# A change to a kernel

A Trainium2 kernel in raw Bass. Each change is traced through the code before it is run; then its result is given, and at the end why.

## The inputs

From the reference program:

~~~python
D_MODEL = 2048
BATCH = 1
SEQ = 512
DEPTH = 1
DEC_BATCH = 8
DEC_SEQ = 1
PAST_LEN = 4096
PAGE_SIZE = 128
GLA_HEADS = 4
GLA_KEY_W = D_MODEL // 2
GLA_VAL_W = D_MODEL
GLA_DK = GLA_KEY_W // GLA_HEADS
GLA_DV = GLA_VAL_W // GLA_HEADS
GLA_RANK = 16
GLA_GATE_NORM = 16.0
GLA_CHUNK = 64
GMLP_W = D_MODEL // 2
GMLP_GROUPS = 4
GMLP_DG = GMLP_W // GMLP_GROUPS
GMLP_CHUNK = 128
N_MEM = 256
XA_HEADS = 4
XA_W = D_MODEL // 2
XA_DH = XA_W // XA_HEADS
N_BRANCH = 3
PEER_HEADS = 8
PEER_KEY_DIM = 256
PEER_HALF = PEER_KEY_DIM // 2
N_KEYS = 128
N_EXPERTS = N_KEYS * N_KEYS
PEER_TOPK = 16
PEER_BLOCK = 128
EPS = 1e-6
IN_SIZES = (GLA_KEY_W, GLA_KEY_W, GLA_VAL_W, GLA_VAL_W, GLA_RANK, GMLP_W, GMLP_W, XA_W, N_BRANCH * D_MODEL)
IN_COLS = GLA_KEY_W * 2 + GLA_VAL_W * 2 + GLA_RANK + GMLP_W * 2 + XA_W + N_BRANCH * D_MODEL
kernel_name = "hybrid_gla_gmlp_peer_decode_step"
~~~

The reference program's inputs, by name, type and shape:

~~~text
x_prompt: float32 [1, 512, 2048]
x_sample: float32 [8, 1, 2048]
mem_prompt: float32 [1, 256, 2048]
state_gla: float32 [1, 8, 4, 256, 512]
cache_mem_k: float32 [1, 8, 256, 4, 256]
cache_mem_v: float32 [1, 8, 256, 4, 256]
norm_mix_g: float32 [1, 2048]
w_in: float32 [1, 2048, 15376]
b_gate: float32 [1, 6144]
w_alpha_up: float32 [1, 16, 1024]
b_alpha: float32 [1, 1024]
gla_norm_g: float32 [1, 2048]
gmlp_ln_g: float32 [1, 1024]
gmlp_ln_b: float32 [1, 1024]
gmlp_w_s: float32 [1, 4, 128, 128]
gmlp_b_s: float32 [1, 4, 128]
mem_norm_g: float32 [1, 2048]
w_mem_kv: float32 [1, 2048, 2048]
w_br_gla: float32 [1, 2048, 2048]
w_br_gmlp: float32 [1, 1024, 2048]
w_br_xattn: float32 [1, 1024, 2048]
w_out: float32 [1, 2048, 2048]
norm_ffn_g: float32 [1, 2048]
peer_w_q: float32 [1, 2048, 2048]
peer_sub_k1: float32 [1, 8, 128, 128]
peer_sub_k2: float32 [1, 8, 128, 128]
peer_u: float32 [1, 16384, 2048]
peer_v: float32 [1, 16384, 2048]
norm_final_g: float32 [2048]
~~~

## The kernel

This version passes the check below. Parts that the changes do not touch are left out, as marked.

~~~python
from contextlib import ExitStack
from dataclasses import dataclass
import numpy as np
import concourse.bass as bass
from concourse import mybir
from concourse.alu_op_type import AluOpType as ALU
ACT = mybir.ActivationFunctionType
AX = mybir.AxisListType
F32 = mybir.dt.float32
F32R = mybir.dt.float32r
U32 = mybir.dt.uint32
P = 128
D = 2048
KT = D // P
TP = 512
TS = 8
TN = TP + TS
MEM = 256
EPS = 1e-6
HEADS = 4
# ... lines 21 to 23 left out
CH = 128
NCH = TP // CH
SUB = 32
GATE_NORM = 16.0
# ... lines 28 to 41 left out
GP = 2 * CH
WA = GP + TS
WB = GP
# ... lines 45 to 47 left out
N_XQ = 16
N_Q = N_XQ + 8
N_K = N_Q + 8
N_V = N_K + 8
N_LOW = N_V + 16
N_GU = N_LOW + 1
N_GV = N_GU + 8
N_R = N_GV + 8
N_G = N_R + 16
N_BA = N_G + 48
N_BC = N_BA + 16
N_BB = N_BC + 8
N_OUT = N_BB + 8
N_WQ = N_OUT + 16
N_END = N_WQ + 16
N_U0 = N_R + 12
N_UNITS = N_U0 + 4 * TS
# ... lines 65 to 68 left out
def outputs_before(n):
    return n + max(0, min(n, N_OUT) - N_BC)
# ... lines 71 to 91 left out
def mixer_kernel(nc, ins, outs):
    ctx = ExitStack()
    with ctx:
        def sb(name, shape, dt, at):
            return nc.alloc_sbuf_tensor_at("sb_" + name, shape, dt, offset=SBUF0 + at)
        def sem(name):
            return ctx.enter_context(nc.semaphore(name))
        def dram(name, shape):
            return nc.dram_tensor("dram_" + name, shape, F32).ap()
        ident = sb("ident", [P, P], F32, 0)
        ones = sb("ones", [P, P], F32, 512)
# ... lines 103 to 108 left out
        small = sb("small", [P, 64], F32, 2688)
# ... lines 110 to 114 left out
        R_RAW = 9344
        raw = sb("raw", [P, 3, D], F32, R_RAW)
        R_M = R_RAW + 3 * 8192
        R_SM = R_M + 97792
        R_P = R_SM + 3808
# ... lines 120 to 149 left out
        low = sb("low", [RANK, GP], F32, R_M + 94720)
        keep = sb("keep", [P, GP], F32, R_M + 96768)
        states = [sb(f"states{i}", [P, 2, DV], F32, R_M + 33280 + 4096 * i) for i in range(2)]
# ... lines 153 to 159 stand in the diff
        vs = sb("vs", [P, KT, TS], F32, R_SM + 512)
        es = sb("es", [P, 8, TS], F32, R_SM + 1024)
# ... lines 162 to 167 left out
        qes = sb("qes", [P, 8, TS], F32, R_P + 66560)
        qks = sb("qks", [P, 8, TS], F32, R_P + 66816)
        qk = sb("qk", [P, HEADS, TS], F32, R_P + 67072)
# ... lines 171 to 174 left out
        xqs = sb("xqs", [P, 8, TS], F32, R_SM + 3040)
        rs = bra[:, :, GP:WA]
        merged = sb("merged", [P, KT, WA], F32, R_M + 33280)
        xq = sb("xq", [P, 8, GP], F32, R_M + 50176)
        kvt = sb("kvt", [P, 16, MEM], F32, R_M + 58624)
        vmem = sb("vmem", [P, 2, 1024], F32, R_M + 66816)
# ... lines 181 to 193 stand in the diff
        vn = sb("vn", [P, 2, 1024], F32, R_M + 75264)
        gated = sb("gated", [P, 2, 8, CH], F32, R_M + 83456)
# ... lines 196 to 252 left out
        gfin = sb("gfin", [P, D], F32, R_RAW + 16384)
        squares = sb("squares", [P, D], F32, R_RAW + 8192)
        htok2 = sb("htok2", [TS, D], F32, R_RAW)
# ... lines 256 to 262 stand in the diff
        sc_dram = dram("sc", [2 * P, D])
        a_dram = dram("a", [P, NK, P])
# ... lines 265 to 274 left out
        out_ready = sem("out_ready")
# ... lines 276 to 284 left out
        normed = sem("normed")
        act_hi = sem("act_hi")
# ... lines 287 to 307 stand in the diff
        gv_loaded = sem("gv_loaded")
        gu_loaded = sem("gu_loaded")
# ... lines 310 to 322 left out
        chunk_loaded = sem("chunk_loaded")
# ... lines 324 to 333 left out
        rows_turned = sem("rows_turned")
        rows_tok = sem("rows_tok")
# ... lines 336 to 339 left out
        o_normed = sem("o_normed")
# ... lines 341 to 343 left out
        state_done = sem("state_done")
# ... lines 345 to 348 left out
        st_out = [sem(f"st_out{i}") for i in range(2)]
# ... lines 350 to 356 left out
        samples_loaded = sem("samples_loaded")
# ... lines 358 to 369 left out
        pool_made = sem("pool_made")
# ... lines 371 to 414 left out
        def split_lo(dve, n, slot):
            dve.wait_ge(hi_ready, n + 1)
            nc.vector.tensor_tensor(split[:, slot, 1, :], raw[:, slot, :], split[:, slot, 0, :],
                                    ALU.subtract).then_inc(lo_ready, 1)
# ... lines 419 to 446 left out
        def load_b(sp, k):
            if k >= len(BLOCKS_B):
                return
# ... lines 450 to 456 stand in the diff
        def bank_b(q):
# ... lines 458 to 471 left out
        def seg_loop(eng, n0, n1, body):
            if n1 - n0 == 1 or n0 == 0:
                k = 1 if n1 - n0 == 1 else 2
                for n in range(n0, n0 + k):
                    body(n, n % 2, (n - n % 2) // 2)
                n0 += k
            assert (n1 - n0) % 2 == 0
            if n0 < n1:
                with eng.Fori(0, (n1 - n0) // 2) as i:
                    for b in range(2):
                        n = n0 + b
                        body(i * 2 + n, n % 2, i + (n - n % 2) // 2)
# ... lines 484 to 489 left out
        def with_units(n0):
            return N_U0 <= n0 < N_UNITS
        def sp_samples_first(sp):
            sp.wait_ge(z_stored[0], 16 * ((N_GU + 1) // 2))
# ... lines 494 to 500 stand in the diff
                sp.dma_start(states[h][:], state_of(ins["state"], 0, h)).then_inc(st_in[h], 16)
# ... lines 502 to 516 stand in the diff
            unit = n - N_U0
            sp.wait_ge(st_done, unit + 1)
            sp.dma_start(state_of(outs["gla_s"], s, h), states[h % 2][:]).then_inc(st_out[h % 2], 16)
            sp.wait_ge(st_read, unit + 1)
            if h == HEADS - 1 and not last:
                sp.dma_start(vrow[:], row_of(v_dram, s + 1)).then_inc(vrow_loaded, 16)
                sp.dma_start(qrow[:], row_of(q_dram, s + 1)).then_inc(vrow_loaded, 16)
            if h < 2 or not last:
                k = bass.ds(s * HEADS + (h + 2), 1)
                sp.dma_start(states_t[h % 2][:], ins["stateT"][k].rearrange("a p j d -> p (a j) d")).then_inc(st_in[h % 2], 16)
                src = ins["state"].rearrange("s h k v -> (s h) k v")[k].rearrange("a (k p) v -> p (a k) v", p=P)
                sp.wait_ge(st_out[h % 2], s * 32 + 16 * (h // 2 + 1))
                sp.dma_start(states[h % 2][:], src).then_inc(st_in[h % 2], 16)
        def act_samples_start(act):
# ... lines 531 to 538 left out
            for b in range(4):
                last = nc.scalar.activation(v8[:, b * 512:(b + 1) * 512], psum[0:TS, 6 + b % 2, :], ACT.Copy)
                if b == 1:
                    last.then_inc(rows_tok, 1)
                    act.wait_ge(rows_turned, 2)
            last.then_inc(rows_tok, 1)
            act.wait_ge(gx_ready, 2)
            nc.scalar.activation(es[:], gxs[:], ACT.Exp, scale=1.0 / GATE_NORM)
# ... lines 547 to 553 stand in the diff
                act.drain()
            act.wait_ge(st_in[h % 2], s * 64 + 32 * (h // 2 + 1))
            for dt in range(2):
                last = nc.scalar.activation(states[h % 2][:, dt, :], states[h % 2][:, dt, :], ACT.Copy,
                                            scale=es_cur[:, 2 * h + dt, :])
            last.then_inc(st_scaled, 1)
        def dve_samples_first(dve):
# ... lines 561 to 567 stand in the diff
            nc.vector.scalar_tensor_tensor(out=gxs[:], in0=gxs[:], scalar=0.0, in1=gys[:], op0=ALU.min,
                                           op1=ALU.subtract).then_inc(gx_ready, 1)
        def dve_samples_products(dve):
            dve.wait_ge(es_ready, 1)
            nc.vector.tensor_tensor(qes[:], qs[:], es[:], ALU.mult)
# ... lines 573 to 580 stand in the diff
        def dve_samples_done(dve):
            dve.drain()
            nc.vector.tensor_tensor(os_[:], os_[:], qkv[:], ALU.add).then_inc(os_ready, 1)
# ... lines 584 to 603 left out
        def pe_samples_first(pe):
            pe.wait_ge(low_loaded, 32)
            for f in range(8):
                last = nc.tensor.matmul(psum[:, 4, f * TS:(f + 1) * TS], w_up[:, f * P:(f + 1) * P], low_s[:],
# ... lines 608 to 614 stand in the diff
                last = nc.tensor.transpose(psum[0:TS, 6 + (f // 4) % 2, (f % 4) * P:(f % 4 + 1) * P], vs[:, f, :], ident[:])
            last.then_inc(rows_turned, 1)
# ... lines 617 to 626 stand in the diff
            pool.drain()
            nc.gpsimd.affine_select(out=ident[:], in_=ident[:], pattern=[[-1, P]], compare_op=ALU.not_equal,
# ... lines 629 to 631 left out
        def sp_phase0(sp):
            sp.dma_start(memx[:], ins["memT"]).then_inc(mem_loaded, 16)
# ... lines 634 to 639 left out
        def sp_project(sp):
            for n0, n1, func, ntok in PLAIN:
# ... lines 642 to 647 left out
                def body(n, slot, u, ntok=ntok):
                    load_block(sp, n + 2, slot)
                    sp.wait_ge(evac_done, n + 1)
                    dst = z[bass.ds(n, 1), :, 0:ntok].rearrange("a p t -> (a p) t")
                    sp.dma_start(dst, zst2[:, slot, 0:ntok]).then_inc(z_stored[slot], 16)
                if with_units(n0):
                    def both(n, slot, u, s, h, last=n1 == N_UNITS, body=body):
                        body(n, slot, u)
# ... lines 656 to 663 stand in the diff
            act.wait_ge(mem_loaded, 16)
# ... lines 665 to 667 left out
            nc.scalar.activation(rstd[:, 0:MEM], ssum[:, 0:MEM], ACT.Sqrt).then_inc(root_out, 1)
            act.wait_ge(normed, 1)
            nc.scalar.activation(memr[:, 0], memx[:], ACT.Copy).then_inc(act_hi, 1)
# ... lines 671 to 695 left out
        def act_project(act):
            for n0, n1, func, ntok in PLAIN:
# ... lines 698 to 701 left out
                def body(n, slot, u, s=None, h=None, func=func, ntok=ntok, n0=n0):
                    split_hi(act, n + 1, 1 - slot, u + 1 + slot, n)
                    if func == ACT.Sigmoid:
                        nc.scalar.activation(bcur[:, slot:slot + 1], pcols[:, bass.ds(n + (C_BG - N_G), 1)], ACT.Copy)
                        act.drain()
                    if h is not None:
                        act_unit(act, n, s, h)
                    act.wait_ge(out_ready, n + 1)
                    if not isinstance(n, int) or n >= 2:
                        act.wait_ge(z_stored[slot], u * 16)
                    bias = bcur[:, slot:slot + 1] if func == ACT.Sigmoid else 0.0
                    w = min(ntok, WA)
                    last = nc.scalar.activation(zst2[:, slot, 0:w], pair_of(slot, w), func, bias=bias)
                    if ntok == WZ:
                        last = nc.scalar.activation(zst2[:, slot, WA:WZ], psum[:, 2 * slot + 1, 0:WB], func, bias=bias)
                    last.then_inc(evac_done, 1)
                    if n0 == 0:
                        act_norm_x(act, n)
                if n0 == 0:
                    for n in range(n1):
# ... lines 722 to 727 stand in the diff
            nc.vector.memset(ones[:], 1.0).then_inc(const_made, 1)
            split_lo(dve, 0, 0)
            dve.wait_ge(const_loaded, 16)
            dve.wait_ge(squares_ready, 1)
            nc.vector.tensor_reduce(ssum[:, 0:MEM], sqm[:].rearrange("p k t -> p t k"), AX.X, ALU.add).then_inc(sums_ready, 1)
            dve.wait_ge(spread_ready, 1)
            nc.vector.tensor_scalar(ssum[:, 0:MEM], psum[:, 4, 0:MEM], 1.0 / D, EPS, ALU.mult, ALU.add).then_inc(root_in, 1)
# ... lines 735 to 790 left out
        def dve_project(dve):
            for n0, n1, func, ntok in PLAIN:
# ... lines 793 to 797 left out
                    def body(n, slot, u, s, h):
                        split_lo(dve, n + 1, 1 - slot)
                        dve_unit(dve, n, s, h)
                    unit_loop(dve, n0, n1, body)
                else:
                    if n0 == N_GV:
                        dve_samples_first(dve)
                    if n0 == N_R:
# ... lines 806 to 815 stand in the diff
            pe.wait_ge(sums_ready, 1)
            nc.tensor.matmul(psum[:, 4, 0:MEM], ones[:], ssum[:, 0:MEM], start=True, stop=True).then_inc(spread_ready, 1)
            pe.wait_ge(act_hi, 1)
            pe.wait_ge(act_lo, 1)
        def pe_spread(pe, reduced, w):
            pe.wait_ge(sums_ready, reduced)
            nc.tensor.matmul(psum[:, 4, 0:w], ones[:], ssum[:, 0:w], start=True, stop=True).then_inc(spread_ready, 1)
        def pe_project(pe):
            for n0, n1, func, ntok in PLAIN:
                def body(n, slot, u, ntok=ntok):
                    pe.wait_ge(hi_ready, n + 1)
                    pe.wait_ge(lo_ready, n + 1)
                    if not isinstance(n, int) or n >= 2:
                        pe.wait_ge(evac_done, n - 1)
                    if ntok == MEM:
                        last = products(pe, slot, of_mem, range(KT), 0, 2 * slot, MEM)
                    else:
                        last = products(pe, slot, of_a, range(KT), 0, 2 * slot, WA)
                    if ntok == WZ:
                        last = products(pe, slot, of_b, range(KT), 0, 2 * slot + 1, WB)
                    last.then_inc(out_ready, 1)
# ... lines 837 to 850 left out
                if n0 == N_R:
                    pe_samples_turn(pe, 1)
# ... lines 853 to 858 stand in the diff
            return (n - N_XQ) % 4
        Z_B = tuple(Z_A[k] + len(range(k, N_R - N_XQ, 4)) for k in range(4))
# ... lines 861 to 886 left out
            return slice(c % 2 * CH, (c % 2 + 1) * CH)
# ... lines 888 to 893 stand in the diff
                sp.dma_start(state[:], state_dram[:]).then_inc(rc_loaded, 16)
            load_chunk(sp, g.c0, ((qc, N_Q, 8), (kc, N_K, 8)), chunk_loaded)
            sp.dma_start(bra[:, :, 0:g.w], z[N_R:N_G, :, g.z0:g.z0 + g.w].rearrange("n p t -> p n t")).then_inc(rc_loaded, 16)
# ... lines 897 to 905 left out
            dst = outs["gla_p"].rearrange("h (k p) v -> p (h k) v", p=P) if g.b else state_dram[:]
# ... lines 907 to 994 left out
        def act_gla(act, g):
# ... lines 996 to 1011 left out
            def sub_exps(c, i):
                act.wait_ge(sub_in, 4 * c + i + 1)
                nc.scalar.activation(qi[:, i % 2], qi[:, i % 2], ACT.Exp, scale=1.0 / GATE_NORM)
                nc.scalar.activation(ki[:, i % 2, :, 0:rows_of(i)], ki[:, i % 2, :, 0:rows_of(i)], ACT.Exp,
                                     scale=1.0 / GATE_NORM).then_inc(sub_exp, 1)
# ... lines 1017 to 1022 left out
            for c in chunks(g):
                if c > g.c0:
                    act.wait_ge(qe_ready, c + 1)
                    act.wait_ge(state_done, c)
                nc.scalar.activation(eb[:], bcum[:, :, cols(c)], ACT.Exp, scale=1.0 / GATE_NORM).then_inc(eb_ready, 1)
                sub_exps(c, 2)
# ... lines 1029 to 1035 stand in the diff
                if c + 1 < g.c0 + 2:
                    exps_ahead(c + 1)
# ... lines 1038 to 1042 left out
        def dve_gla(dve, g, beside=lambda k: None):
# ... lines 1044 to 1120 left out
            for c in chunks(g):
# ... lines 1122 to 1156 left out
                nc.vector.tensor_scalar(norm_a[:], psum[:, 7, :].rearrange("p (h t) -> p h t", h=HEADS), 1.0 / DV, EPS,
                                        ALU.mult, ALU.add).then_inc(root_in, 1)
# ... lines 1159 to 1162 left out
                v4 = vc[:].rearrange("p (h j) t -> p h j t", h=HEADS)
                nc.vector.tensor_tensor(v4, psum[:, 0:4, :].rearrange("p h (j t) -> p h j t", j=4),
# ... lines 1165 to 1203 stand in the diff
                if h >= 2:
                    pe.wait_ge(att_exp, h0 + h)
# ... lines 1206 to 1210 left out
                last.then_inc(att_scores, 1)
            def values(h, dt, mt):
                if g.b:
# ... lines 1214 to 1268 stand in the diff
                for mt in range(2):
                    for tt in range(2):
                        last = nc.tensor.transpose(psum[:, 4 + mt, tt * P:(tt + 1) * P],
                                                   prob[:, h % 2, tt, mt * P:(mt + 1) * P], ident[:])
# ... lines 1273 to 1279 stand in the diff
                elif h > 0:
                    pe.wait_ge(br_hi, BR_A + h)
                for dt in range(2):
                    for mt in range(2):
                        last = nc.tensor.matmul(psum[:, 6 + dt, 0:GP], values(h, dt, mt), probt[:, h % 2, mt, :],
# ... lines 1285 to 1298 stand in the diff
                    act.wait_ge(att_turned, one + h - 1)
                for tt in range(2):
                    c = 16 + 16 * (h % 2) + tt
                    last = nc.scalar.activation(prob[:, h % 2, tt, :], psum[:, 2 * (h % 2), tt * MEM:(tt + 1) * MEM],
                                                ACT.Exp, bias=small[:, c:c + 1], scale=1.0 / 16,
                                                accum_out=small[:, c + 8:c + 9])
                last.then_inc(att_exp, 1)
            exps(0)
# ... lines 1307 to 1321 stand in the diff
                if h + 2 < HEADS:
                    exps(h + 2)
                act.wait_ge(att_out, g.h0 + h + 1)
                dst = brb[:, 2 * h:2 * h + 2, :] if g.b else br2[:, 0, 2 * h:2 * h + 2, 0:GP]
                nc.scalar.activation(dst, psum[:, 6:8, 0:GP], ACT.Copy).then_inc(br_hi, 1)
# ... lines 1327 to 1354 stand in the diff
                dve.drain()
                nc.vector.tensor_scalar(small[:, c:c + 2], small[:, c + 4:c + 6], 1.0 / 16, None,
                                        ALU.mult).then_inc(att_max, 1)
            def divide(h):
                c = 16 + 16 * (h % 2)
                dve.wait_ge(att_exp, one + h + 1)
                nc.vector.reciprocal(small[:, c + 8:c + 10], small[:, c + 8:c + 10])
                dve.drain()
                nc.vector.tensor_tensor(prob[:, h % 2], prob[:, h % 2],
                                        small[:, c + 8:c + 10].unsqueeze(2).to_broadcast([P, 2, MEM]),
                                        ALU.mult).then_inc(att_prob, 1)
            maxima(0)
            maxima(1)
            beside(1)
            divide(0)
# ... lines 1370 to 1379 stand in the diff
                    maxima(h + 2)
                    beside(1)
                    divide(h + 2)
                if g.samples:
                    dve.wait_ge(br_hi, h + 2)
# ... lines 1385 to 1398 left out
        def sp_merge(sp, n0, n1, gates=(True, True)):
            def body(n, slot, u, outs_):
                load_block(sp, n + 2, slot)
                for m, pair, _, _, _ in outs_:
                    sp.wait_ge(evac_done, m + 1)
                    if gates[slot]:
                        load_gate(sp, m + 2, pair)
            merge_loop(sp, n0, n1, body)
        def act_merge(act, n0, n1):
            def body(n, slot, u, outs_):
                split_hi(act, n + 1, 1 - slot, u + 1 + slot, outs_[0][0])
            merge_loop(act, n0, n1, body)
        def dve_merge(dve, n0, n1, first):
            def body(n, slot, u, outs_):
                split_lo(dve, n + 1, 1 - slot)
                for m, pair, _, j, use in outs_:
                    dve.wait_ge(out_ready, m + 1)
                    dve.wait_ge(gate_landed[pair], (use + 1) * 16)
                    at = merged[:, bass.ds(j, 1), :].rearrange("p a t -> p (a t)")
                    dst = at if first else zst[:, pair, :]
                    nc.vector.tensor_tensor(dst, pair_of(pair), gt[:, pair, :], ALU.mult).then_inc(evac_done, 1)
                    if not first:
                        dve.drain()
                        nc.vector.tensor_tensor(at, at, zst[:, pair, :], ALU.add)
            merge_loop(dve, n0, n1, body)
        def pe_merge(pe, n0, n1, acts, kts, ready=None):
            def body(n, slot, u, outs_, ready=None):
                pe.wait_ge(hi_ready, n + 1)
                pe.wait_ge(lo_ready, n + 1)
                for m, pair, w0, _, _ in outs_:
                    pe.wait_ge(evac_done, m - 1)
                    products(pe, slot, acts, kts, w0, 2 * pair, WA, ready=ready).then_inc(out_ready, 1)
# ... lines 1431 to 1653 left out
            def body(n, slot, u, m, j):
                split_hi(act, n + 1, 1 - slot, u + 1 + slot, m)
                act.wait_ge(out_ready, m + 1)
                nc.scalar.activation(pq[:, bass.ds(j, 1), :].rearrange("p a t -> p (a t)"), pair_of(slot),
                                     ACT.Copy).then_inc(evac_done, 1)
# ... lines 1659 to 1682 left out
            def body(n, slot, u, m, j):
                split_lo(dve, n + 1, 1 - slot)
                dve.wait_ge(out_ready, m + 1)
                at = x1[:, bass.ds(j, 1), :].rearrange("p a t -> p (a t)")
                nc.vector.tensor_tensor(at, pair_of(slot), at, ALU.add).then_inc(evac_done, 1)
                dve.drain()
                nc.vector.tensor_tensor(sq2[:], at, at, ALU.mult)
                dve.drain()
                nc.vector.tensor_tensor(ssum[:], ssum[:], sq2[:], ALU.add)
# ... lines 1692 to 1727 left out
            def body(n, slot, u, m, j, ready=None):
                pe.wait_ge(hi_ready, n + 1)
                pe.wait_ge(lo_ready, n + 1)
                pe.wait_ge(evac_done, m - 1)
                products(pe, slot, of_a, range(KT), 0, 2 * slot, WA, ready=ready).then_inc(out_ready, 1)
# ... lines 1733 to 2509 left out
        def _(pool):
# ... lines 2511 to 2517 stand in the diff
        return np.asarray(inputs[name])
# ... lines 2519 to 2538 left out
    x = np.concatenate([a("x_prompt")[0, 0:GP], a("x_sample")[:, 0], a("x_prompt")[0, GP:TP]])
    return {
# ... lines 2541 to 2548 stand in the diff
        "b_spat": a("gmlp_b_s").reshape(1, HEADS * CH),
        "w_first": np.ascontiguousarray(a("gmlp_w_s")[0, :, 0, 0]),
# ... lines 2551 to 2561 left out
def kernel(**inputs):
# ... lines 2563 to 2566 left out
    ins = {k[3:]: nc.dram_tensor(k, v.shape, mybir.dt.from_np(v.dtype), kind="ExternalInput").ap() for k, v in arrays.items()}
    outs = {k: nc.dram_tensor(f"out_{k}", shape, F32, kind="ExternalOutput").ap() for k, shape in _OUTS}
# ... lines 2569 to 2575 left out
~~~

## The check

Each version is built for the chip and then run in the instruction-level simulator with its race detector on. The run must end, and the outputs must be finite and agree with the reference within bounds. A version can fail by a data race, a semaphore race, a deadlock, NaN or inf, wrong values, a read of memory that it has not written, or a refusal by the build. The simulator fills memory that was never written with NaN and refuses most reads of bytes that still belong to an earlier tile.

## Change 1, to the kernel above

~~~diff
--- before.py
+++ after.py
@@ -153,7 +153,7 @@
         vrow = sb("vrow", [P, D], F32, R_M + 41472)
         states_t = [sb(f"states_t{i}", [P, 4, DK], F32, R_M + 49664 + 4096 * i) for i in range(2)]
         qrow = sb("qrow", [P, 1024], F32, R_M + 57856)
-        q8 = sb("q8", [TS, 1024], F32, R_M + 66048)
+        q8 = sb("q8", [TS, D], F32, R_M + 66048)
         v8 = sb("v8", [TS, D], F32, R_M + 86528)
         qs = sb("qs", [P, 8, TS], F32, R_SM)
         ks = sb("ks", [P, 8, TS], F32, R_SM + 256)
@@ -181,13 +181,14 @@
         kvtok = sb("kvtok", [P, 2, 2048], F32, R_M)
         br2 = sb("br2", [P, 2, 8, WA], F32R, R_M + 16384)
         brb = sb("brb", [P, 8, WB], F32, R_M + 16384)
-        qmask = sb("qmask", [P, 2, 32 * 32], F32, R_M + 75008)
         prob_s = sb("prob_s", [32, MEM], F32, R_M + 83200)
         prob = sb("prob", [P, 2, 2, MEM], F32, R_M + 84224)
         probt = sb("probt", [P, 2, 2, GP], F32, R_M + 88320)
-        cache = [sb(f"cache{i}", [P, 8 * MEM], F32, at) for i, at in
-                 enumerate([R_RAW + 16384, R_P + 66560] + [R_P + 32768 + 8192 * k for k in range(4)])]
+        cache = [sb(f"cache{i}", [P, 8 * MEM], F32, R_M + at) for i, at in enumerate((33280, 41472, 49664, 66048))]
         CACHES = len(cache)
+        att_rows = [sb(f"att_rows{i}", [P, HEADS * MEM], F32, R_M + 74240 + 4096 * i) for i in range(2)]
+        scores_s = sb("scores_s", [P, 2, TS * HEADS], F32, R_M + 82432)
+        att_s = sb("att_s", [P, 8, TS], F32, R_P + 67776)
         gv = sb("gv", [P, 8, WA], F32, R_M + 50176)
         gu = sb("gu", [P, 8, WA], F32, R_M + 58624)
         lnrow = sb("lnrow", [P, 2, 1024], F32, R_M + 67072)
@@ -256,7 +257,8 @@
         psum = ctx.enter_context(nc.psum_tensor("psum", [P, 8, 512], F32))
         z = dram("z", [N_BA, P, WZ])
         v_dram = dram("v", [TS, D])
-        q_dram = dram("q", [TS, 1024])
+        q_dram = dram("q", [TS, D])
+        prob_dram = dram("prob", [TS * HEADS, MEM])
         state_dram = dram("state", [P, 8, DV])
         x1_dram = dram("x1", [TN, D])
         h2_dram = dram("h2", [P + TS, D])
@@ -287,21 +289,20 @@
         act_lo = sem("act_lo")
         gate_landed = [sem("gate_landed0"), sem("gate_landed1")]
         xq_loaded = sem("xq_loaded")
+        att_row = [sem("att_row0"), sem("att_row1")]
         kvt_loaded = sem("kvt_loaded")
         cache_landed = [sem(f"cache_landed{i}") for i in range(CACHES)]
         cache_used = sem("cache_used")
-        qm_ready = sem("qm_ready")
         att_scores = sem("att_scores")
         att_max = sem("att_max")
         att_exp = sem("att_exp")
         att_prob = sem("att_prob")
         att_turned = sem("att_turned")
+        prob_stored = sem("prob_stored")
         att_probt = sem("att_probt")
         att_out = sem("att_out")
-        samp_copied = sem("samp_copied")
-        samp_turned = sem("samp_turned")
-        krows_turned = sem("krows_turned")
-        krows_tok = sem("krows_tok")
+        kv_turned = sem("kv_turned")
+        kv_tok = sem("kv_tok")
         out_stored = sem("out_stored")
         br_hi = sem("br_hi")
         br_lo = sem("br_lo")
@@ -450,7 +451,6 @@
             if k < 3:
                 sp.wait_ge(hi_ready, N_END)
                 sp.wait_ge(lo_ready, N_END)
-                sp.wait_ge(cache_used, 2 * TS)
             else:
                 sp.wait_ge(out_ready, out_b(BLOCKS_B[k - 3] + 1))
             sp.dma_start(raw[:, k % 3, :], ins["wstream"][BLOCKS_B[k]]).then_inc(raw_landed[k % 3], 16)
@@ -494,7 +494,7 @@
             sp.wait_ge(z_stored[1], 16 * (N_GU // 2))
             sp.dma_start(low_s[:], z[N_LOW, 0:RANK, GP:WA]).then_inc(low_loaded, 16)
             sp.dma_start(w_up[:], ins["w_up"]).then_inc(low_loaded, 16)
-            for dst, n, k in ((qs, N_Q, 8), (ks, N_K, 8), (vs, N_V, 16)):
+            for dst, n, k in ((qs, N_Q, 8), (ks, N_K, 8), (vs, N_V, 16), (xqs, N_XQ, 8)):
                 sp.dma_start(dst[:], z[n:n + k, :, GP:WA].rearrange("n p t -> p n t")).then_inc(samples_loaded, 16)
         def sp_samples_start(sp):
             for h in range(2):
@@ -502,15 +502,15 @@
                 sp.dma_start(states_t[h][:], ins["stateT"][h]).then_inc(st_in[h], 16)
             sp.wait_ge(rows_tok, 2)
             sp.dma_start(v_dram[:], v8[:]).then_inc(samples_loaded, 16)
-            sp.wait_ge(samples_loaded, 64)
+            sp.wait_ge(samples_loaded, 80)
             sp.dma_start(vrow[:], row_of(v_dram, 0)).then_inc(vrow_loaded, 16)
         def sp_samples_q(sp):
             sp.wait_ge(rows_tok, 3)
             sp.dma_start(q_dram[:], q8[:]).then_inc(samples_loaded, 16)
-            sp.wait_ge(samples_loaded, 80)
+            sp.wait_ge(samples_loaded, 96)
             sp.dma_start(qrow[:], row_of(q_dram, 0)).then_inc(vrow_loaded, 16)
-        def row_of(rows, s):
-            return rows[bass.ds(s, 1), :].rearrange("a f -> (a f)").partition_broadcast(P)
+        def row_of(rows, s, half=0):
+            return rows[bass.ds(s, 1), 1024 * half:D if rows is v_dram else 1024 * (half + 1)].rearrange("a f -> (a f)").partition_broadcast(P)
         def state_of(table, s, h):
             return table[bass.ds(s, 1), h].rearrange("a (k p) v -> p (a k) v", p=P)
         def sp_unit(sp, n, s, h, last):
@@ -547,7 +547,7 @@
             act.drain().then_inc(es_ready, 1)
         def act_samples_q(act):
             act.wait_ge(rows_turned, 3)
-            nc.scalar.activation(q8[:].rearrange("s (b f) -> s b f", b=2), psum[0:TS, 4:6, :], ACT.Copy).then_inc(rows_tok, 1)
+            nc.scalar.activation(q8[:].rearrange("s (b f) -> s b f", b=4), psum[0:TS, 4:8, :], ACT.Copy).then_inc(rows_tok, 1)
         def act_unit(act, n, s, h):
             if h == 0:
                 nc.scalar.activation(es_cur[:], es[:, :, bass.ds(s, 1)], ACT.Copy)
@@ -561,7 +561,7 @@
             dve.wait_ge(up_ready, 1)
             nc.vector.tensor_tensor(gxs[:], psum[:, 4, 0:64].rearrange("p (f s) -> p f s", f=8),
                                     pcols[:, C_BA:C_BA + 8].unsqueeze(2).to_broadcast([P, 8, TS]), ALU.add).then_inc(gx_ready, 1)
-            dve.wait_ge(samples_loaded, 48)
+            dve.wait_ge(samples_loaded, 64)
             nc.vector.tensor_scalar(qs[:], qs[:], DK ** -0.5, None, ALU.mult).then_inc(qe_ready, 1)
         def dve_samples_start(dve):
             dve.wait_ge(gy_ready, 1)
@@ -573,8 +573,8 @@
             nc.vector.tensor_tensor(qks[:], qs[:], ks[:], ALU.mult)
             dve.drain().then_inc(qes_ready, 1)
         def dve_samples_own(dve):
-            dve.wait_ge(rows_turned, 3)
-            nc.vector.tensor_reduce(qk[:], psum[:, 6, 0:64].rearrange("p (h d s) -> p h s d", h=HEADS, d=2), AX.X, ALU.add)
+            dve.wait_ge(rows_turned, 4)
+            nc.vector.tensor_reduce(qk[:], psum[:, 4, 0:64].rearrange("p (h d s) -> p h s d", h=HEADS, d=2), AX.X, ALU.add)
             dve.drain()
             nc.vector.tensor_tensor(qkv[:].rearrange("p (h j) s -> p h j s", h=HEADS), vs[:].rearrange("p (h j) s -> p h j s", h=HEADS),
                                     qk[:].unsqueeze(2).to_broadcast([P, HEADS, 4, TS]), ALU.mult)
@@ -608,7 +608,7 @@
                                         start=True, stop=True)
             last.then_inc(up_ready, 1)
         def pe_samples_turn(pe, half):
-            pe.wait_ge(samples_loaded, 48)
+            pe.wait_ge(samples_loaded, 64)
             if half == 1:
                 pe.wait_ge(rows_tok, 1)
             for f in range(8 * half, 8 * half + 8):
@@ -617,10 +617,87 @@
         def pe_samples_q(pe):
             pe.wait_ge(qes_ready, 1)
             pe.wait_ge(rows_tok, 2)
-            for f in range(8):
-                nc.tensor.transpose(psum[0:TS, 4 + f // 4, (f % 4) * P:(f % 4 + 1) * P], qes[:, f, :], ident[:])
-            nc.tensor.matmul(psum[:, 6, 0:64], ones[:], qks[:].rearrange("p f s -> p (f s)"), start=True,
+            for half, x in enumerate((qes, xqs)):
+                for f in range(8):
+                    last = nc.tensor.transpose(psum[0:TS, 4 + 2 * half + f // 4, (f % 4) * P:(f % 4 + 1) * P], x[:, f, :], ident[:])
+            last.then_inc(rows_turned, 1)
+        def pe_samples_own(pe):
+            pe.wait_ge(rows_tok, 3)
+            nc.tensor.matmul(psum[:, 4, 0:64], ones[:], qks[:].rearrange("p f s -> p (f s)"), start=True,
                              stop=True).then_inc(rows_turned, 1)
+        ATT_MAX, ATT_EXP, ATT_V = 8, 10, 12
+        def load_cache(sp, i):
+            if i >= CACHES:
+                sp.wait_ge(cache_used, i - CACHES + 1)
+            src = ins["kcache"][i] if i < TS else ins["vcache"][i - TS]
+            sp.dma_start(cache[i % CACHES][:], src.rearrange("p a b -> p (a b)")).then_inc(cache_landed[i % CACHES], 16)
+        def load_att_row(sp, i):
+            if i >= 2:
+                sp.wait_ge(cache_used, i - 1)
+            src = row_of(q_dram, i, 1) if i < TS else \
+                prob_dram[(i - TS) * HEADS:(i - TS + 1) * HEADS, :].rearrange("h m -> (h m)").partition_broadcast(P)
+            sp.dma_start(att_rows[i % 2][:], src).then_inc(att_row[i % 2], 16)
+        def sp_samples_attention(sp, b):
+            if b == -1:
+                for k in range(2):
+                    sp.wait_ge(st_out[k], 16 * TS * HEADS // 2)
+                for i in range(CACHES):
+                    load_cache(sp, i)
+                for i in range(2):
+                    load_att_row(sp, i)
+            if 0 <= b < TS:
+                if b + 2 < TS:
+                    load_att_row(sp, b + 2)
+                load_cache(sp, b + CACHES)
+            if b == ATT_EXP:
+                sp.wait_ge(att_prob, 1)
+                sp.dma_start(prob_dram[:], prob_s[:]).then_inc(prob_stored, 16)
+                sp.wait_ge(prob_stored, 16)
+                for i in range(TS, TS + 2):
+                    load_att_row(sp, i)
+            if ATT_V <= b < ATT_V + TS:
+                i = b - ATT_V + TS
+                if i + 2 < 2 * TS:
+                    load_att_row(sp, i + 2)
+                if i + CACHES < 2 * TS:
+                    load_cache(sp, i + CACHES)
+        def att_item(dve, i, outs_of):
+            dve.wait_ge(cache_landed[i % CACHES], 16 * (i // CACHES + 1))
+            dve.wait_ge(att_row[i % 2], 16 * (i // 2 + 1))
+            for h in range(HEADS):
+                for k in range(2):
+                    c0 = k * 1024 + h * 256 if i < TS else (2 * h + k) * MEM
+                    x = cache[i % CACHES][:, c0:c0 + 256]
+                    last = nc.vector.tensor_tensor_reduce(x, x, att_rows[i % 2][:, h * 256:(h + 1) * 256], 1.0, 0.0,
+                                                          ALU.mult, ALU.add, outs_of(h, k))
+            last.then_inc(cache_used, 1)
+        def dve_samples_attention(dve, b):
+            if b < TS:
+                att_item(dve, b, lambda h, k: scores_s[:, k, b * HEADS + h:b * HEADS + h + 1])
+                if b == TS - 1:
+                    dve.drain().then_inc(att_scores, 1)
+            if b == ATT_MAX:
+                dve.wait_ge(att_turned, 1)
+                nc.vector.tensor_reduce(small[0:32, 4:5], psum[0:32, 7, 0:MEM], AX.X, ALU.max, negate=True)
+                dve.drain()
+                nc.vector.tensor_scalar(small[0:32, 0:1], small[0:32, 4:5], 1.0 / 16, None, ALU.mult).then_inc(att_max, 1)
+            if b == ATT_EXP:
+                dve.wait_ge(att_exp, 1)
+                nc.vector.reciprocal(small[0:32, 8:9], small[0:32, 8:9])
+                dve.drain()
+                nc.vector.tensor_scalar(prob_s[:], prob_s[:], small[0:32, 8:9], None, ALU.mult).then_inc(att_prob, 1)
+            if ATT_V <= b < ATT_V + TS:
+                t = b - ATT_V
+                att_item(dve, TS + t, lambda h, k: att_s[:, 2 * h + k, t:t + 1])
+        def pe_samples_scores(pe):
+            pe.wait_ge(att_scores, 1)
+            for mt in range(2):
+                last = nc.tensor.transpose(psum[0:32, 7, mt * P:(mt + 1) * P], scores_s[:, mt, :], ident[:])
+            last.then_inc(att_turned, 1)
+        def act_samples_exp(act):
+            act.wait_ge(att_max, 1)
+            nc.scalar.activation(prob_s[:], psum[0:32, 7, 0:MEM], ACT.Exp, bias=small[0:32, 0:1], scale=1.0 / 16,
+                                 accum_out=small[0:32, 8:9]).then_inc(att_exp, 1)
         def pool_constants(pool):
             nc.gpsimd.memset(ident[:], 0.0)
             nc.gpsimd.memset(tri[:], DK ** -0.5)
@@ -656,8 +733,10 @@
                         sp_unit(sp, n, s, h, last)
                     unit_loop(sp, n0, n1, both)
                 elif n0 == N_UNITS:
-                    sp.dma_start(xqs[:], z[N_XQ:N_Q, :, GP:WA].rearrange("n p t -> p n t")).then_inc(xq_loaded, 16)
-                    seg_loop(sp, n0, n1, body)
+                    sp_samples_attention(sp, -1)
+                    for n in range(n0, n1):
+                        body(n, n % 2, n // 2)
+                        sp_samples_attention(sp, n - N_UNITS)
                 else:
                     seg_loop(sp, n0, n1, body)
         def act_phase0(act):
@@ -722,6 +801,10 @@
                         body(n, n % 2, n // 2)
                 elif with_units(n0):
                     unit_loop(act, n0, n1, body)
+                elif n0 == N_UNITS:
+                    seg_loop(act, n0, n0 + ATT_EXP, body)
+                    act_samples_exp(act)
+                    seg_loop(act, n0 + ATT_EXP, n1, body)
                 else:
                     seg_loop(act, n0, n1, body)
         def dve_phase0(dve):
@@ -806,10 +889,13 @@
                         dve_samples_start(dve)
                     if n0 == N_R + 4:
                         dve_samples_products(dve)
-                    if n0 == N_R + 8:
+                    if n0 == N_UNITS:
                         dve_samples_own(dve)
-                    if n0 == N_UNITS:
                         dve_samples_done(dve)
+                        for n in range(n0, n1):
+                            split_lo(dve, n + 1, 1 - n % 2)
+                            dve_samples_attention(dve, n - N_UNITS)
+                        continue
                     seg_loop(dve, n0, n1, lambda n, slot, u: split_lo(dve, n + 1, 1 - slot))
         def pe_phase0(pe):
             pe.wait_ge(const_made, 3)
@@ -853,6 +939,13 @@
                     pe.wait_ge(act_lo, 9)
                 if n0 == N_R + 8:
                     pe_samples_q(pe)
+                if n0 == N_U0:
+                    pe_samples_own(pe)
+                if n0 == N_UNITS:
+                    seg_loop(pe, n0, n0 + ATT_MAX, body)
+                    pe_samples_scores(pe)
+                    seg_loop(pe, n0 + ATT_MAX, n1, body)
+                    continue
                 seg_loop(pe, n0, n1, body)
         Z_A = ((N_BA + 1) // 2, N_BA // 2, 0, 0)
         def z_slot(n):
@@ -888,6 +981,7 @@
         def sp_gla(sp, g):
             for k in range(4 if g.b else 2):
                 sp.wait_ge(z_stored[k], 16 * (Z_B if g.b else Z_A)[k])
+            sp.wait_ge(cache_used, 2 * TS)
             sp.dma_start(low[:], z[N_LOW, 0:RANK, g.z0:g.z0 + GP]).then_inc(low_loaded, 16)
             if g.b:
                 sp.dma_start(w_up[:], ins["w_up"]).then_inc(low_loaded, 16)
@@ -1029,7 +1123,7 @@
                 sub_exps(c, 3)
                 act.wait_ge(kd_turned, c + 1)
                 nc.scalar.activation(kdtok[:].rearrange("p (b f) -> p b f", b=2), psum[:, 5:7, :], ACT.Copy).then_inc(kd_tok, 1)
-                act.wait_ge(rows_turned, c + 4)
+                act.wait_ge(rows_turned, c + 5)
                 if c > 0:
                     act.wait_ge(kv_ready, 8 * c)
                 nc.scalar.activation(vtok[:].rearrange("p (b f) -> p b f", b=4), psum[:, 0:4, :], ACT.Copy).then_inc(rows_tok, 1)
@@ -1165,39 +1259,22 @@
                                         norm_a[:].unsqueeze(2).to_broadcast([P, HEADS, 4, CH]), ALU.mult).then_inc(o_read, 1)
                 dve.drain()
                 nc.vector.tensor_tensor(rc_of(c), rc_of(c), vc[:], ALU.mult).then_inc(o_normed, 1)
-        def load_cache(sp, i):
-            if i >= CACHES:
-                sp.wait_ge(cache_used, i - CACHES + 1)
-            src = ins["kcache"][i] if i < TS else ins["vcache"][i - TS]
-            sp.dma_start(cache[i % CACHES][:], src.rearrange("p a b -> p (a b)")).then_inc(cache_landed[i % CACHES], 16)
-        def cached(pe, i):
-            pe.wait_ge(cache_landed[i % CACHES], 16 * (i // CACHES + 1))
-            return cache[i % CACHES]
         def sp_attention_first(sp, g):
             sp.wait_ge(o_normed, 3 + 2 * g.b)
             sp.dma_start(xq[:], z[N_XQ:N_Q, :, g.z0:g.z0 + GP].rearrange("n p t -> p n t")).then_inc(xq_loaded, 16)
             if g.samples:
                 sp.dma_start(kvt[:], z[0:16, :, 0:MEM].rearrange("n p t -> p n t")).then_inc(kvt_loaded, 16)
-                load_cache(sp, 0)
-                load_cache(sp, 1)
             else:
                 sp.dma_start(kvt[:, 0:8, :], z[0:8, :, 0:MEM].rearrange("n p t -> p n t")).then_inc(kvt_loaded, 16)
                 sp.dma_start(vmem[:], outs["mem_v"].rearrange("(m p) f -> p m f", p=P)).then_inc(kvt_loaded, 16)
         def sp_attention(sp):
-            sp.wait_ge(out_ready, outputs_before(N_BC))
-            for i in range(2, 2 * TS):
-                load_cache(sp, i)
-            sp.wait_ge(krows_tok, 8)
+            sp.wait_ge(kv_tok, 8)
             for mt in range(2):
                 sp.dma_start(outs["mem_k"][mt * P:(mt + 1) * P, :], kvtok[:, mt, 0:1024]).then_inc(out_stored, 16)
                 sp.dma_start(outs["mem_v"][mt * P:(mt + 1) * P, :], kvtok[:, mt, 1024:2048]).then_inc(out_stored, 16)
         def load_gate(sp, m, slot):
             src = z[bass.ds(m + (N_G - N_BA), 1), :, 0:WA].rearrange("a p t -> (a p) t")
             sp.dma_start(gt[:, slot, :], src).then_inc(gate_landed[slot], 16)
-        def pool_attention(pool):
-            pool.wait_ge(o_normed, 3)
-            pool.wait_ge(state_done, 2)
-            nc.gpsimd.memset(qmask[:], 0.0).then_inc(pool_made, 1)
         def pe_attention(pe, g):
             h0 = g.h0
             def scores(h):
@@ -1214,55 +1291,25 @@
                     return vmem[:, mt, h * 256 + dt * P:h * 256 + (dt + 1) * P]
                 return kvtok[:, mt, 1024 + h * 256 + dt * P:1024 + h * 256 + (dt + 1) * P]
             if g.samples:
-                pe.wait_ge(qm_ready, 1)
-                for s in range(TS):
-                    kc_ = cached(pe, s)
-                    for h in range(HEADS):
-                        for dt in range(2):
-                            i = s * HEADS + h
-                            last = nc.tensor.matmul(psum[0:32, 7, 0:MEM], qmask[:, dt, i * 32:(i + 1) * 32],
-                                                    kc_[:, (2 * h + dt) * MEM:(2 * h + dt + 1) * MEM],
-                                                    start=(i == 0 and dt == 0), stop=(i == 31 and dt == 1))
-                    last.then_inc(cache_used, 1)
                 pe.wait_ge(evac_done, N_BC)
                 pe.wait_ge(kvt_loaded, 16)
-                pe.wait_ge(xq_loaded, 32)
+                pe.wait_ge(xq_loaded, 16)
                 for g_ in range(8):
                     mt, f0 = g_ % 2, 4 * (g_ // 2)
                     if g_ >= 2:
-                        pe.wait_ge(krows_tok, g_ - 1)
+                        pe.wait_ge(kv_tok, g_ - 1)
                     for j in range(4):
                         last = nc.tensor.transpose(psum[:, 4 + g_ % 2, j * P:(j + 1) * P],
                                                    kvt[:, f0 + j, mt * P:(mt + 1) * P], ident[:])
-                    last.then_inc(krows_turned, 1)
+                    last.then_inc(kv_turned, 1)
             else:
                 pe.wait_ge(evac_done, out_b(N_BC))
                 pe.wait_ge(kvt_loaded, 48)
-                pe.wait_ge(xq_loaded, 48)
+                pe.wait_ge(xq_loaded, 32)
             scores(0)
             scores(1)
             if g.samples:
-                pe.wait_ge(att_prob, 1)
-                pe.wait_ge(krows_tok, 8)
-                for mt in range(2):
-                    last = nc.tensor.transpose(psum[:, 4, mt * 32:(mt + 1) * 32], prob_s[:, mt * P:(mt + 1) * P],
-                                               ident[0:32, 0:32])
-                last.then_inc(att_turned, 1)
-                pe.wait_ge(att_probt, 1)
-                for s in range(TS):
-                    vc_ = cached(pe, TS + s)
-                    for h in range(HEADS):
-                        for mt in range(2):
-                            i = s * HEADS + h
-                            c0 = mt * 1024 + h * 256
-                            last = nc.tensor.matmul(psum[0:32, 7, 0:MEM], qmask[:, mt, i * 32:(i + 1) * 32],
-                                                    vc_[:, c0:c0 + 256],
-                                                    start=(i == 0 and mt == 0), stop=(i == 31 and mt == 1))
-                    last.then_inc(cache_used, 1)
-                pe.wait_ge(samp_copied, 1)
-                for dt in range(2):
-                    last = nc.tensor.transpose(psum[:, 7, dt * 32:(dt + 1) * 32], prob_s[:, dt * P:(dt + 1) * P], ident[0:32, 0:32])
-                last.then_inc(samp_turned, 1)
+                pe.wait_ge(kv_tok, 8)
             one = g.b + h0 if g.b else 1
             for h in range(HEADS):
                 pe.wait_ge(att_prob, one + h + 1)
@@ -1273,7 +1320,7 @@
                 last.then_inc(att_turned, 1)
                 if h + 2 < HEADS:
                     scores(h + 2)
-                pe.wait_ge(att_probt, one + h + 1)
+                pe.wait_ge(att_probt, h0 + h + 1)
                 if g.samples:
                     pe.wait_ge(br_hi, h + 1)
                     pe.wait_ge(br_lo, h + 1)
@@ -1285,14 +1332,8 @@
                                                 start=(mt == 0), stop=(mt == 1))
                 last.then_inc(att_out, 1)
         BR_A = 5 + 3
-        def samples_out(h):
-            return psum[:, 7, 0:64].rearrange("p (d s h) -> p d s h", d=2, h=HEADS)[:, :, :, h]
         def act_attention(act, g):
             one = 1 + g.h0
-            if g.samples:
-                act.wait_ge(att_max, 1)
-                nc.scalar.activation(prob_s[:], psum[0:32, 7, 0:MEM], ACT.Exp, bias=small[0:32, 0:1], scale=1.0 / 16,
-                                     accum_out=small[0:32, 8:9]).then_inc(att_exp, 1)
             def exps(h):
                 act.wait_ge(att_max, one + h + 1)
                 if h >= 2:
@@ -1307,15 +1348,8 @@
             exps(1)
             act.wait_ge(state_stored, 16 + 16 * g.b)
             if g.samples:
-                act.wait_ge(att_turned, 1)
-                nc.scalar.activation(qmask[:, :, ::33], psum[:, 4, 0:64].rearrange("p (m i) -> p m i", m=2),
-                                     ACT.Copy).then_inc(att_probt, 1)
                 act.wait_ge(cache_used, 2 * TS)
-                nc.scalar.activation(prob_s[:], psum[0:32, 7, 0:MEM], ACT.Copy).then_inc(samp_copied, 1)
-                act.wait_ge(samp_turned, 1)
-                for h in range(HEADS):
-                    last = nc.scalar.activation(br2[:, 0, 2 * h:2 * h + 2, GP:WA], samples_out(h), ACT.Copy)
-                last.then_inc(br_hi, 1)
+                nc.scalar.activation(br2[:, 0, :, GP:WA], att_s[:], ACT.Copy).then_inc(br_hi, 1)
             for h in range(HEADS):
                 act.wait_ge(att_turned, one + h + 1)
                 nc.scalar.activation(probt[:, h % 2], psum[:, 4:6, 0:GP], ACT.Copy).then_inc(att_probt, 1)
@@ -1327,28 +1361,13 @@
         def dve_attention(dve, g, beside=lambda k: None):
             one = 1 + g.h0
             if g.samples:
-                dve.wait_ge(pool_made, 3)
-                dve.wait_ge(xq_loaded, 16)
-                for dt in range(2):
-                    last = nc.vector.tensor_copy(
-                        qmask[:, dt, ::33].rearrange("p (s h) -> p s h", h=HEADS),
-                        xqs[:, dt::2, :].rearrange("p h s -> p s h"))
-                last.then_inc(qm_ready, 1)
-                dve.wait_ge(cache_used, TS)
-                nc.vector.tensor_reduce(small[0:32, 4:5], psum[0:32, 7, 0:MEM], AX.X, ALU.max, negate=True)
-                dve.drain()
-                nc.vector.tensor_scalar(small[0:32, 0:1], small[0:32, 4:5], 1.0 / 16, None, ALU.mult).then_inc(att_max, 1)
                 for k in range(8):
-                    dve.wait_ge(krows_turned, k + 1)
+                    dve.wait_ge(kv_turned, k + 1)
                     nc.vector.tensor_copy(kvtok[:, k % 2, 512 * (k // 2):512 * (k // 2 + 1)],
-                                          psum[:, 4 + k % 2, :]).then_inc(krows_tok, 1)
-                dve.wait_ge(att_exp, 1)
-                nc.vector.reciprocal(small[0:32, 8:9], small[0:32, 8:9])
-                dve.drain()
-                nc.vector.tensor_scalar(prob_s[:], prob_s[:], small[0:32, 8:9], None, ALU.mult).then_inc(att_prob, 1)
+                                          psum[:, 4 + k % 2, :]).then_inc(kv_tok, 1)
             def maxima(h):
                 c = 16 + 16 * (h % 2)
-                dve.wait_ge(att_scores, g.h0 + h + 1)
+                dve.wait_ge(att_scores, g.h0 + h + 2)
                 nc.vector.tensor_reduce(small[:, c + 4:c + 6],
                                         psum[:, 2 * (h % 2), :].rearrange("p (u m) -> p u m", m=MEM),
                                         AX.X, ALU.max, negate=True)
@@ -1370,10 +1389,7 @@
             divide(1)
             if g.samples:
                 dve.wait_ge(br_hi, 1)
-                for h in range(HEADS):
-                    last = nc.vector.tensor_tensor(br2[:, 1, 2 * h:2 * h + 2, GP:WA], samples_out(h),
-                                                   br2[:, 0, 2 * h:2 * h + 2, GP:WA], ALU.subtract)
-                last.then_inc(br_lo, 1)
+                nc.vector.tensor_tensor(br2[:, 1, :, GP:WA], att_s[:], br2[:, 0, :, GP:WA], ALU.subtract).then_inc(br_lo, 1)
             for h in range(HEADS):
                 if h + 2 < HEADS:
                     beside(2)
@@ -2511,7 +2527,6 @@
             pool_constants(pool)
             pool_peer_constants(pool)
             pool_gla(pool)
-            pool_attention(pool)
             pool_peer(pool)
 def lay_out(inputs):
     def a(name):
@@ -2541,8 +2556,8 @@
         "xT": feature_major(x),
         "memT": feature_major(a("mem_prompt")[0]),
         "wstream": np.ascontiguousarray(stream),
-        "kcache": np.ascontiguousarray(a("cache_mem_k")[0].transpose(0, 2, 3, 1).reshape(TS, 8, P, MEM).transpose(0, 2, 1, 3)),
-        "vcache": np.ascontiguousarray(a("cache_mem_v")[0].reshape(TS, 2, P, 1024).transpose(0, 2, 1, 3)),
+        "kcache": np.ascontiguousarray(a("cache_mem_k")[0].reshape(TS, 2, P, 1024).transpose(0, 2, 1, 3)),
+        "vcache": np.ascontiguousarray(a("cache_mem_v")[0].transpose(0, 2, 3, 1).reshape(TS, 8, P, MEM).transpose(0, 2, 1, 3)),
         "ln_g": a("gmlp_ln_g")[0],
         "ln_b": a("gmlp_ln_b")[0],
         "w_spatT": np.ascontiguousarray(a("gmlp_w_s")[0].transpose(2, 0, 1)),
~~~

### Trace

1. Hunks in order.
- q8 grows to [8, 2048]. qmask goes; cache becomes four buffers in R_M; att_rows, scores_s and att_s are new.
- q_dram widens; prob_dram is new.
- Semaphores att_row, prob_stored, kv_turned, kv_tok replace qm_ready, samp_*, krows_*.
- load_b loses a cache_used wait.
- samples_loaded counts rise by 16 because xqs joins the first loads. row_of takes a half.
- q8 copy reads banks 4-7. The qk matmul moves to bank 4 and rows_turned 4.
- New attention helpers for SP, DVE, PE and ACT run beside units N_UNITS to N_BA.
- sp_gla waits cache_used 16; vtok waits c + 5.
- Old sample attention leaves pe, act, dve and pool; counts for xq_loaded, att_scores, att_probt follow.
- Host layouts of kcache and vcache are exchanged.

2. Addresses, relative to R_M. q8 ends at 66048 + 8192 = 74240, where att_rows start; they end at 82432; scores_s takes 256 bytes to 82688; prob_s is 83200 to 84224. v8 starts at 86528. Caches are 33280-41472 (the two states), 41472-49664 (vrow), 49664-57856 (states_t), 66048-74240 (q8). qrow at 57856-61952 and the next 4096 bytes are skipped. Does g.a need w_up kept? Yes: only g.b reloads it, so it must survive. Its address is left out; a 4096-byte gap at 61952, exactly 1024 floats, is untouched by the caches. att_s at R_P + 67776 follows qk and unprinted buffers; whether GLA reuses it is not printed.

3. Are the old contents finished when cache loads begin? At b = -1 SP runs `sp.wait_ge(st_out[k], 16 * TS * HEADS // 2)`, which is 256: 16 stores of 16 on each semaphore. sp_unit has also waited `st_done` and `st_read` for the last unit. q8 was read by the DMA into q_dram, covered by `samples_loaded, 96`. All four slots are free.

4. Sample loads: four DMAs give 64, v_dram 80, q_dram 96. PE and DVE wait 64, SP waits 80 and 96. In `1024 * half:D if rows is v_dram else 1024 * (half + 1)` the conditional is the upper bound, so v gives 0:2048, q half 0 gives 0:1024, half 1 gives 1024:2048. The counts match. xqs is loaded earlier than before at R_SM + 3040; no printed buffer covers it.

5. PSUM for q: transposes write banks 4-7 after `rows_tok, 2`, when ACT has read v from 6 and 7, and after qes_ready, when DVE has read bank 4. ACT copies four banks to q8 as b=4, f=512 and raises rows_tok to 3. pe_samples_own waits 3 before writing bank 4, so it does not meet that read. DVE reads bank 4 at rows_turned 4. GLA's first transpose is then 5 at c = 0, which is `c + 5`. rows_tok totals are unchanged.

6. Length: N_UNITS = N_R + 12 + 32 = N_R + 44; N_BA = N_R + 64. There are 20 units, b = 0..19, and ATT_V + TS = 20. PE splits 8 and 12, ACT 10 and 10, all even, so seg_loop's assert holds. Slots and u equal n % 2 and n // 2 in the unrolled loops.

7. First trips. SP loads caches 0-3 and rows 0, 1. DVE item 0 waits 16 and 16, then cache_used becomes 1. SP b = 0 waits 1 for row 2 and 1 for cache 4 in slot 0. Middle, b = 7: cache 11 waits cache_used 8. At b = 10 rows 8 and 9 wait 7 and 8. At b = 12, item 8 ends with cache_used 9; row 10 waits 9, cache 12 waits 9. At b = 15, cache 15 waits 12; at b = 17, row 15 waits 14. The last item gives 16. Row item 8 waits `16 * (8 // 2 + 1)` = 80, the fifth load of that semaphore. Each reload follows the read it replaces.

8. Can the loops lock? DVE b = 7 raises att_scores after split_lo(n0 + 8). PE runs n0..n0+7, then transposes and raises att_turned. DVE b = 8 waits for it after split_lo(n0 + 9), which needs the split_hi at the head of ACT body n0 + 8, itself needing PE output n0 + 7. PE issues that before the transposes, which DVE has already enabled. ACT exp follows body n0 + 9 and needs att_max from b = 8. DVE b = 10 needs split_hi of n0 + 11, made in ACT body n0 + 10 after the exp, and block n0 + 11, loaded by SP at b = 9. SP at b = 10 then waits att_prob from that trip. No edge returns; no cycle appears.

9. Arithmetic. kcache is now [P, 2, 1024] per sample, read at k * 1024 + h * 256 against q of head h: a score for position k * 128 + p in scores_s[p, k, 4b + h]. The transpose places mt at columns mt * 128 of row 4b + h. vcache is [P, 8, 256], read at (2h + k) * 256 against prob row h, into att_s[:, 2h + k, t]. br2 takes feature block 2h + dt, so the order agrees. The reduce writes its product over its own cache slice, which no other slice reads; scale 1/16 stays in the exp.

10. Write and read of small buffers. scores_s reaches PE by `dve.drain().then_inc(att_scores, 1)`. Bank 7 was last read by ACT for v and q before rows_tok 3; PE writes it much later, and the projections use banks 0-3. prob_s goes ACT, att_exp, DVE, att_prob, DMA, and prob_dram is read after `prob_stored, 16`. Does the same-engine chain reciprocal then scale need more? `dve.drain()` stands between; the Trainium skill's Vector page warns that such a scalar is read stale with no separation, and here there is one.

11. Later counts. att_scores has one sample increment, so prompt head h is h0 + h + 2. att_max, att_exp, att_prob and att_turned each still have one. att_probt lost its sample increment, so `h0 + h + 1`. xq_loaded lost one DMA: 16 and 32. kv_tok 8 still precedes `values`. Does dropping qm_ready free PE too early? `pe.wait_ge(evac_done, N_BC)` remains before banks 4 and 5 and scores(0), and merge evacuation on DVE follows GLA. ACT reads att_s after cache_used 16; br_hi and br_lo keep one increment each.

12. The pool block's removal takes one pool_made increment, and its printed wait of 3 goes with it; later unseen waits are left out, so no fault rests on them. load_b's wait guarded raw, which no cache overlaps now. sp_gla's cache_used 16 keeps chunk loads off the cache areas.

13. No printed line gives a failure. The riskiest access is the cache loads over states and vrow, closed by the st_out waits of 256 together with st_read; the remaining risk is in unprinted addresses near att_s and xqs and in unprinted pool_made waits. The forecast is a pass.

Verdict before the run: it passes the check (chance of passing: 75 in 100).

### Result

The version passed the check. It also gave the right result on a Trainium2 chip.

## Why change 1 passed

A near version failed with a data race:

~~~text
RaceCondition: Single-core race (core 0)
WRITE(sb_qc_89) without proper synchronization with prior op WRITE(sb_cache3_135) which is DVE instruction #804, but this WRITE is only synchronized with DVE instructions through #778. The current op is SDMA packets on HWDGE queue of SP (qSPDynamicHW) engines 0,1,2,3,4,5,6,7,8,9,10,11,12,13,14,15 (#434 on engine 0).
[cut]
~~~

From that version to this one:

~~~diff
--- before.py
+++ after.py
@@ -982,4 +982,5 @@
             for k in range(4 if g.b else 2):
                 sp.wait_ge(z_stored[k], 16 * (Z_B if g.b else Z_A)[k])
+            sp.wait_ge(cache_used, 2 * TS)
             sp.dma_start(low[:], z[N_LOW, 0:RANK, g.z0:g.z0 + GP]).then_inc(low_loaded, 16)
             if g.b:
~~~

The easiest place to break is the hand-over of the cache buffers to GLA. They now lie in R_M, and `att_item` both reads and writes each slice, since `tensor_tensor_reduce(x, x, ...)` puts its product back over `x`. SP then loads chunks into the same area in `sp_gla`.

SP's own last trips do not cover this. Its last cache load, `load_cache(sp, i + CACHES)` for item 15, waits for cache_used 12, and its last row load waits for 14. Items 14 and 15 can still be running on DVE, and item 15 writes cache[15 % 4], which is cache3. The z_stored waits follow ACT's evacuations, and the output of the last block needs from DVE nothing later than the split of that block, which DVE issues one trip earlier, before that trip's attention item.

`sp.wait_ge(cache_used, 2 * TS)` waits for 16, the increment on the last instruction of item 15, before any GLA load.

The near version lacks only that line. Its message names the pair: the DMA write of sb_qc on SP's queue against the write of sb_cache3 by DVE #804, with DVE synchronized only through #778. How the simulator numbers DVE instructions is not shown, so the gap of 26 is not matched to items; but cache3 is written by items 3, 7, 11 and 15, and cache_used 14 covers the first three, so the open write is item 15's. The rule, a DMA write over bytes that another engine has accessed needs a wait that covers that engine's last access, comes from the code and the message.

The trace in hindsight. The forecast was right. Step 12 decided it, with "sp_gla's cache_used 16 keeps chunk loads off the cache areas", and step 7 gives the counts 12 and 14 that show why the wait is needed. Step 13 named the other end of the caches' life, the loads over states and vrow, as the riskiest access; that end is closed too, by st_out at 256, but the near version broke at the hand-over to GLA.

Steps 2 and 4 left addresses near att_s, w_up and xqs open, and step 12 the pool_made waits outside the print; the pass settles these for the simulator, and the correct chip run shows no harm there.

To carry over. When buffers move into memory that a later phase reloads by DMA, check that the loading queue waits for the last item's count, since the waits of its own buffer rotation stop short of the final items.
